# A change to a kernel

A Trainium2 kernel in Tile. Each change is traced through the code before it is run; then its result is given, and at the end why.

## The inputs

From the reference program:

~~~python
D_MODEL = 1024
BATCH = 1
SEQ = 256
DEPTH = 2
N_EVEN = (DEPTH + 1) // 2
N_ODD = DEPTH // 2
D_FF = 2816
EPS = 1e-6
ROPE_THETA = 500000.0
HEAD_DIM = 64
ROT_DIM = HEAD_DIM // 4
Q_BLOCK = 128
NEG = -1e30
BIG = 1e30
LRU_WIDTH = D_MODEL // 2
LRU_BLOCKS = 8
LRU_BLOCK_DIM = LRU_WIDTH // LRU_BLOCKS
CONV_WIDTH = 4
LRU_C = 8.0
MOBA_HEADS = (D_MODEL // 2) // HEAD_DIM
MOBA_WIDTH = MOBA_HEADS * HEAD_DIM
MOBA_BLOCK = 256
MOBA_TOPK = 3
IN0_WIDTH = 2 * LRU_WIDTH + 3 * MOBA_WIDTH
MIX0_WIDTH = LRU_WIDTH + MOBA_WIDTH
NSA_HEADS = D_MODEL // HEAD_DIM
NSA_KV_GROUPS = 2
NSA_HPG = NSA_HEADS // NSA_KV_GROUPS
CMP_LEN = 32
CMP_STRIDE = 16
SEL_BLOCK = 64
SEL_TOPK = 16
WINDOW = 512
CMP_HIDDEN = 128
NSA_QD = NSA_HEADS * HEAD_DIM
NSA_KVD = NSA_KV_GROUPS * HEAD_DIM
IN1_WIDTH = NSA_QD + 6 * NSA_KVD + 3 * NSA_HEADS
MIX1_WIDTH = NSA_QD
kernel_name = "hybrid_lru_moba_nsa_macaron_adaln"
_drawn_inputs = setup_inputs
def setup_inputs(seed: int = 0) -> dict:
    key = jax.random.key(seed)
    ks = jax.random.split(key, 24)
    f32 = jnp.float32
    D = D_MODEL
    def nrm(k, shape, s):
        return s * jax.random.normal(k, shape, f32)
    a8 = jax.random.uniform(ks[14], (N_EVEN, LRU_WIDTH), f32, 0.9, 0.999)
    sig = a8 ** (1.0 / LRU_C)
    return {
        "x": nrm(ks[0], (BATCH, SEQ, D), 1.0),
        "c": nrm(ks[1], (BATCH, D), 1.0),
        "mod_w": nrm(ks[2], (DEPTH, D, 9 * D), 0.5 * D ** -0.5),
        "mod_b": nrm(ks[3], (DEPTH, 9 * D), 0.02),
        "norm_g": 1.0 + nrm(ks[4], (DEPTH, 3, D), 0.05),
        "ffn_w1": nrm(ks[5], (DEPTH, 2, D, 2 * D_FF), D ** -0.5),
        "ffn_w2": nrm(ks[6], (DEPTH, 2, D_FF, D), D_FF ** -0.5),
        "mix0_in_w": nrm(ks[7], (N_EVEN, D, IN0_WIDTH), D ** -0.5),
        "lru_conv_w": nrm(ks[8], (N_EVEN, CONV_WIDTH, LRU_WIDTH), CONV_WIDTH ** -0.5),
        "lru_conv_b": nrm(ks[9], (N_EVEN, LRU_WIDTH), 0.02),
        "lru_wa": nrm(ks[10], (N_EVEN, LRU_BLOCKS, LRU_BLOCK_DIM, LRU_BLOCK_DIM), LRU_BLOCK_DIM ** -0.5),
        "lru_ba": nrm(ks[11], (N_EVEN, LRU_BLOCKS, LRU_BLOCK_DIM), 0.02),
        "lru_wx": nrm(ks[12], (N_EVEN, LRU_BLOCKS, LRU_BLOCK_DIM, LRU_BLOCK_DIM), LRU_BLOCK_DIM ** -0.5),
        "lru_bx": nrm(ks[13], (N_EVEN, LRU_BLOCKS, LRU_BLOCK_DIM), 0.02),
        "lru_lambda": jnp.log(sig) - jnp.log1p(-sig),
        "mix0_out_w": nrm(ks[15], (N_EVEN, MIX0_WIDTH, D), MIX0_WIDTH ** -0.5),
        "mix1_in_w": nrm(ks[16], (N_ODD, D, IN1_WIDTH), D ** -0.5),
        "cmp_pos": nrm(ks[17], (N_ODD, 2, CMP_LEN, HEAD_DIM), 0.1),
        "cmp_w1": nrm(ks[18], (N_ODD, 2, CMP_LEN * HEAD_DIM, CMP_HIDDEN), (CMP_LEN * HEAD_DIM) ** -0.5),
        "cmp_w2": nrm(ks[19], (N_ODD, 2, CMP_HIDDEN, HEAD_DIM), CMP_HIDDEN ** -0.5),
        "mix1_out_w": nrm(ks[20], (N_ODD, MIX1_WIDTH, D), MIX1_WIDTH ** -0.5),
        "final_norm_g": 1.0 + nrm(ks[21], (D,), 0.05),
    }
def setup_inputs(seed=0):
    import zlib
    import numpy as np
    out = dict(_drawn_inputs(seed))
    spreads = {}
    factors = {'norm_g': 2.819, 'lru_conv_b': 4.719, 'lru_ba': 8.0, 'lru_bx': 8.0, 'cmp_pos': 7.337}
    for name, (base, spread) in spreads.items():
        noise = np.random.default_rng([zlib.crc32(name.encode()), seed]).standard_normal(out[name].shape)
        drawn = base * np.exp(spread * noise) if base else spread * noise
        out[name] = __import__('jax').numpy.asarray(drawn.astype(out[name].dtype))
    for name, factor in factors.items():
        out[name] = (out[name] * factor).astype(out[name].dtype)
    return out
~~~

## The kernel

This version passes the check below. Parts that the changes do not touch are left out, as marked.

~~~python
from contextlib import ExitStack
import numpy as np
import concourse.bass as bass
import concourse.tile as tile
from concourse import mybir
from concourse._compat import with_exitstack
F32 = mybir.dt.float32
F32R = mybir.dt.float32r
BF16 = mybir.dt.bfloat16
ACTF = mybir.ActivationFunctionType
ALU = mybir.AluOpType
AX = mybir.AxisListType
P = 128
D = 1024
KD = 8
S = 256
NFF = 22
EPS = 1e-6
NEG = -1e30
RAW_BUFS = 7
SPL_BUFS = 7
XTRA = 5
HEAD = 6
CST = dict(ident=(0, 128), tri=(128, 256), rot=(384, 128), ropec=(512, 256), ropes=(768, 256),
           cmask=(1024, 32), valid=(1056, 2), vsel=(1058, 512))
NCST = 1570
PRM = dict(ng=(0, 48), fg=(48, 8), mb=(56, 144), cw=(200, 16), cb=(216, 4), ba=(220, 4), bx=(224, 4),
           lam=(228, 4), pos=(232, 32))
NPRM = 264
def ffn_order(head):
    seq = []
    for j in range(head):
        seq += [("a", j), ("b", j)]
    for j in range(head - 2):
        seq.append(("o", j))
    for j in range(head, NFF):
        seq += [("a", j), ("b", j)] + [("o", q) for q in o_after(head, j)]
    return seq + [("o", NFF - 2), ("o", NFF - 1)]
def o_after(head, j):
    if head > 2 or j > 4:
        return [j - 2]
    return [[], [0], [1, 2]][j - 2]
class Stream:
    def __init__(self, nc, pool, junk, cond, wst, mst, modraw, items, halved):
        self.halved = halved
        self.nc, self.pool, self.junk, self.cond = nc, pool, junk, cond
        self.wst, self.mst, self.modraw = wst, mst, modraw
        self.items = items
        self.dma_ptr = 0
        self.ptr = 0
        self.raw = {}
        self.split = {}
        self.n_free = 0
        self.done_m = set()
    def issue(self):
        while self.dma_ptr < len(self.items) and self.dma_ptr - self.ptr < RAW_BUFS:
            kind, i = self.items[self.dma_ptr]
            t = self.pool.tile([P, 1024], F32, tag="raw", name="raw", bufs=RAW_BUFS)
            self.nc.sync.dma_start(out=t, in_=(self.wst if kind == "w" else self.mst)[i])
            self.raw[self.dma_ptr] = t
            self.dma_ptr += 1
    def step(self):
        nc = self.nc
        if self.ptr >= len(self.items):
            return False
        kind, i = self.items[self.ptr]
        raw = self.raw.pop(self.ptr)
        if kind == "w":
            pool, bufs = self.extra if i in range(SPL_BUFS, SPL_BUFS + XTRA) else (self.pool, SPL_BUFS)
            h = pool.tile([P, 1024], F32R, tag="wh", name="wh", bufs=bufs)
            l = pool.tile([P, 1024], F32R, tag="wl", name="wl", bufs=bufs)
            nc.scalar.activation(out=h, in_=raw, func=ACTF.Copy)
            n = 2 if i in self.halved else 1
            for o in range(0, 1024, 1024 // n):
                cols = slice(o, o + 1024 // n)
                nc.vector.tensor_tensor(out=l[:, cols], in0=raw[:, cols], in1=h.bitcast(F32)[:, cols],
                                        op=ALU.subtract)
            self.split[i] = (h, l)
        else:
            nc.vector.scalar_tensor_tensor(
                out=self.junk, in0=raw, scalar=1.0, in1=self.cond, op0=ALU.mult, op1=ALU.mult,
                accum_out=self.modraw[i // 8][:, i % 8:i % 8 + 1])
            self.done_m.add(i)
        self.ptr += 1
        self.issue()
        return True
    def need(self, i):
        while i not in self.split:
            assert self.step(), "stream blocked"
        return self.split[i]
    def need_m(self, i):
        while i not in self.done_m:
            assert self.step(), "stream blocked"
    def free(self, i):
        assert i == self.n_free
        del self.split[i]
        self.n_free += 1
@with_exitstack
def hybrid_trunk_kernel(ctx: ExitStack, tc: tile.TileContext, xT, c, wst, mst, prm_d, cst_d, wab_d, cw1_d, cw2_d,
                        out_d, n0, n1):
    nc = tc.nc
    V, A, PE, G = nc.vector, nc.scalar, nc.tensor, nc.gpsimd
    const = ctx.enter_context(tc.tile_pool(name="const", bufs=1))
    wp = ctx.enter_context(tc.tile_pool(name="wp", bufs=1))
    tmp = ctx.enter_context(tc.tile_pool(name="tmp", bufs=2))
    accp = ctx.enter_context(tc.tile_pool(name="accp", bufs=2, space=bass.MemoryType.PSUM))
# ... lines 107 to 110 left out
    def banks_for(name, n, n_y):
        banks4.close()
        psq["ps"] = banks4.enter_context(tc.tile_pool(name=name, bufs=n, space=bass.MemoryType.PSUM))
        if n_y:
            psq["y"] = banks4.enter_context(tc.tile_pool(name=name + "y", bufs=n_y, space=bass.MemoryType.PSUM))
    def banks_std():
        banks4.close()
        upper.close()
        psq["ob"] = upper.enter_context(tc.tile_pool(name="accq", bufs=2, space=bass.MemoryType.PSUM))
        banks_for("psp", 4, 0)
    def banks_att():
        banks4.close()
        upper.close()
        pool = banks4.enter_context(tc.tile_pool(name="att", bufs=1, space=bass.MemoryType.PSUM))
        def bank(tag, n):
            return pool.tile([P, n, 512] if n > 1 else [P, 512], F32, tag=tag, name=tag)
        return bank
    banks_std()
    def ps():
        return psq["ps"].tile([P, 512], F32, tag="ps", name="ps")
    def ybank():
        return psq["y"].tile([P, 512], F32, tag="y", name="y")
    def oa():
        return accp.tile([P, 512], F32, tag="oa", name="oa")
    def ob():
        return psq["ob"].tile([P, 512], F32, tag="ob", name="ob")
    def mm(out, lhsT, rhs, start, stop=False):
        PE.matmul(out, lhsT, rhs, start=start, stop=stop, skip_group_check=True)
    def mm3(out, a, b, start, stop=False):
        mm(out, a[0], b[0], start)
        mm(out, a[0], b[1], False)
        mm(out, a[1], b[0], False, stop)
    def move(out, in_):
        nc.sync.dma_start(out=out.bitcast(F32), in_=in_.bitcast(F32))
    def split(h, l, src):
        A.activation(out=h, in_=src, func=ACTF.Copy)
        V.tensor_tensor(out=l, in0=src, in1=h.bitcast(F32), op=ALU.subtract)
    def at(w, k):
        return w[0][:, k * P:(k + 1) * P], w[1][:, k * P:(k + 1) * P]
    prm = const.tile([P, NPRM], F32, name="prm")
    nc.sync.dma_start(out=prm, in_=prm_d)
    cond = const.tile([P, D], F32, name="cond")
    nc.sync.dma_start(out=cond[0:1], in_=c.partition_broadcast(1))
    x = const.tile([P, KD, S], F32, name="x")
    nc.sync.dma_start(out=x, in_=xT)
    cst = const.tile([P, NCST], F32, name="cst")
    def C(name):
        o, n = CST[name]
        return cst[:, o:o + n]
    def PR(name):
        o, n = PRM[name]
        return prm[:, o:o + n]
    junk = const.tile([P, D], BF16, name="junk")
    modraw = [const.tile([P, 8], F32, name=f"modraw{i}") for i in range(18)]
    modv = [const.tile([P, 8], F32, name=f"modv{i}") for i in range(18)]
    HH = const.tile([P, KD, S + 2], F32R, name="HH")
    HL = const.tile([P, KD, S + 2], F32R, name="HL")
    G.memset(HH[:, :, S + 1:S + 2].bitcast(F32), 0.0)
    G.memset(HL[:, :, S + 1:S + 2].bitcast(F32), 0.0)
    ones = const.tile([P, P], F32, name="ones")
    G.memset(ones, 1.0)
    over_d = const.tile([P, 1], F32, name="over_d")
    G.memset(over_d, 1.0 / D)
    epst = const.tile([P, 1], F32, name="epst")
    G.memset(epst, EPS)
    dummy = const.tile([P, 1], F32, name="dummy")
    def hk(k, w=S):
        return HH[:, k, 0:w], HL[:, k, 0:w]
    def in_order():
        return tc.manual_schedule(engines={nc.tensor.engine, nc.vector.engine, nc.scalar.engine})
    def preload(func, after):
        A.activation(out=dummy, in_=after, func=func, scale=0.0, bias=epst)
    nf0, nf = len(ffn_order(HEAD)), len(ffn_order(2))
    base = {}
    off = 0
# ... lines 186 to 188 left out
    def weave(w0, nw, ms, lead, tail):
        out, mi = [], 0
        for q in range(nw):
            out.append(("w", w0 + q))
            want = 0 if q < lead else -(-len(ms) * (q + 1 - lead) // (nw - lead - tail))
            while mi < min(want, len(ms)):
                out.append(("m", ms[mi]))
                mi += 1
        return out
# ... lines 198 to 209 left out
    st = Stream(nc, wp, junk, cond, wst, mst, modraw, items, halved)
# ... lines 211 to 214 left out
    sp8 = const.tile([P, 4], F32, name="sp8")
    nsp8 = const.tile([P, 4], F32, name="nsp8")
    sp_t = const.tile([P, 6, 4], F32, name="sp_t")
# ... lines 218 to 242 left out
    def mod_chunk(n):
        if n not in made:
            made.add(n)
            for i in range(8 * n, 8 * n + 8):
                st.need_m(i)
            V.tensor_tensor(out=modv[n], in0=modraw[n], in1=PR("mb")[:, 8 * n:8 * n + 8], op=ALU.add)
        return modv[n]
    def gain(l, i, k0=0, k1=KD):
        o = 8 * (3 * l + i)
        return PR("ng")[:, o + k0:o + k1]
    cache = {}
    def params(l, i):
        if (l, i) not in cache:
            a = const.tile([P, 8], F32, name=f"amp{l}{i}")
            V.scalar_tensor_tensor(out=a, in0=mod_chunk(9 * l + 3 * i + 1), scalar=1.0, in1=gain(l, i),
                                   op0=ALU.add, op1=ALU.mult)
            cache[l, i] = a, mod_chunk(9 * l + 3 * i)
        return cache[l, i]
    def gate_of(l, i):
        if ("g", l, i) not in cache:
            g = mod_chunk(9 * l + 3 * i + 2)
            if i != 1:
                h = const.tile([P, 8], F32, name=f"hg{l}{i}")
                V.tensor_scalar(out=h, in0=g, scalar1=0.5, scalar2=None, op0=ALU.mult)
                g = h
            cache["g", l, i] = g
        return cache["g", l, i]
    class Stats:
        def __init__(self):
            self.s = tmp.tile([P, 2 * S], F32, tag="sqs", name="sqs", bufs=1)
            self.f = self.s[:, 0:S]
            self.sq = [None] * 4
        def square(self, b, ds=None):
            if self.sq[b] is None:
                self.sq[b] = tmp.tile([P, 2 * S], F32, tag="sq", name="sq", bufs=4)
            if ds is None:
                A.activation(out=self.sq[b], in_=x[:, 2 * b:2 * b + 2].rearrange("p k t -> p (k t)"),
                             func=ACTF.Square)
            else:
                for d in ds:
                    o = d % 2 * S
                    A.activation(out=self.sq[b][:, o:o + S], in_=x[:, d], func=ACTF.Square)
        def add(self, b):
            V.tensor_tensor(out=self.s, in0=self.sq[0] if b == 1 else self.s, in1=self.sq[b], op=ALU.add)
        def fold(self):
            V.tensor_tensor(out=self.f, in0=self.s[:, 0:S], in1=self.s[:, S:2 * S], op=ALU.add)
        def add_half(self, b, h):
            V.tensor_tensor(out=self.f, in0=self.f, in1=self.sq[b][:, h * S:(h + 1) * S], op=ALU.add)
        def sums(self):
            self.bank = ob()
            for t in range(2):
                mm(self.bank[:, t:t + 1], self.f[:, t * P:(t + 1) * P], over_d, t == 0, t == 1)
        def root(self):
            rt, rs = [tmp.tile([P, 2], F32, tag=t, name=t) for t in ("rt", "rs")]
            A.activation(out=rt, in_=self.bank[:, 0:2], func=ACTF.Sqrt, bias=epst)
            V.reciprocal(out=rs, in_=rt)
            return rs
        def spread(self):
            rs = self.root()
            self.dg = tmp.tile([P, S], F32, tag="t", name="dg", bufs=3)
            for t in range(2):
                V.tensor_scalar(out=self.dg[:, t * P:(t + 1) * P], in0=ident, scalar1=rs[:, t:t + 1], scalar2=None,
                                op0=ALU.mult)
        def bcast(self):
            mm(self.bank[:, S:2 * S], ones, self.dg, False, True)
            rbs = tmp.tile([P, S], F32, tag="rbs", name="rbs", bufs=1)
            A.activation(out=rbs, in_=self.bank[:, S:2 * S], func=ACTF.Copy)
            return rbs
    def update(d, accs, gate):
        V.scalar_tensor_tensor(out=x[:, d], in0=accs[d // 2][:, d % 2 * S:d % 2 * S + S], scalar=gate[:, d:d + 1],
                               in1=x[:, d], op0=ALU.mult, op1=ALU.add)
    def transition(prev, amp, shift, p0, lag):
        steps, accs, gate, after = prev
# ... lines 316 to 320 left out
        def group(k):
            for q in range(4):
                mm3(banks[q][:, 0:S + 2], at(ws[q], k), hk(k, S + 2), k == 0, k == KD - 1)
        def high(d):
            A.activation(out=HH[:, d, 0:S], in_=x[:, d], func=ACTF.Identity, scale=amp[:, d:d + 1])
        def low(d):
            V.scalar_tensor_tensor(out=HL[:, d, 0:S], in0=x[:, d], scalar=amp[:, d:d + 1],
                                   in1=HH[:, d, 0:S].bitcast(F32), op0=ALU.mult, op1=ALU.subtract)
        def pair(b):
            steps[b]()
            update(2 * b, accs, gate)
            update(2 * b + 1, accs, gate)
            if b == 3:
                sts.square(b)
            high(2 * b)
            high(2 * b + 1)
            if b < 3:
                sts.square(b)
# ... lines 339 to 354 left out
        for _ in range(4):
# ... lines 356 to 370 left out
    def make_h(ks, rbs, amp, shift, hook=None):
        ts = {}
        def low(k):
            V.scalar_tensor_tensor(out=HL[:, k, 0:S], in0=ts.pop(k), scalar=shift[:, k:k + 1],
                                   in1=HH[:, k, 0:S].bitcast(F32), op0=ALU.add, op1=ALU.subtract)
        for k in ks:
            t = ts[k] = tmp.tile([P, S], F32, tag="t", name="t", bufs=3)
# ... lines 378 to 384 left out
    def ffn(name, l, i, prev):
        p0 = base[name]
        head = HEAD if prev is None else 2
        idx = {key: p0 + q for q, key in enumerate(ffn_order(head))}
        fp = tc.tile_pool(name=f"ffn{name}", bufs=4)
# ... lines 390 to 392 left out
        def finish(j, sa, in1):
            g = pool.tile([P, S], F32, tag="g", name="g", bufs=2)
            in1(g, sa)
            gh = pool.tile([P, S], F32R, tag="gh", name="gh", bufs=HEAD)
            gl = pool.tile([P, S], F32R, tag="gl", name="gl", bufs=HEAD)
            split(gh, gl, g)
            gs[j] = (gh, gl)
        def evac(j, bank):
            s = pool.tile([P, S], F32, tag="s", name="s", bufs=2)
            A.activation(out=s, in_=bank[:, 0:S], func=ACTF.Silu)
            finish(j, s, lambda g, s: V.tensor_tensor(out=g, in0=s, in1=bank[:, S:2 * S], op=ALU.mult))
        def o_tile(j, d):
            if j == 0 and d % 2 == 0:
                accs[d // 2] = oa() if d < 4 else ob()
            mm3(accs[d // 2][:, d % 2 * S:d % 2 * S + S], at(st.need(idx["o", j]), d), gs[j],
                j == 0 and d % 2 == 0, j == NFF - 1)
        def o_all(j):
            for d in range(KD):
                o_tile(j, d)
            st.free(idx["o", j])
            del gs[j]
        def w1(j, half, k, bank):
            mm3(bank[:, half * S:(half + 1) * S], at(st.need(idx["ab"[half], j]), k), hk(k),
                half == 0 and k == 0, k == KD - 1)
        if prev is None:
# ... lines 418 to 429 left out
            amp = const.tile([P, 8], F32, name="amp00")
            shift = modv[0]
            made.update((0, 1))
            extra = tc.tile_pool(name="extra", bufs=1)
# ... lines 434 to 461 left out
        else:
            amp, shift = params(l, i)
            parts = {}
            def load(j):
                ba, bb = banks[2 * j], banks[2 * j + 1]
                ta = pool.tile([P, S], F32, tag="ta", name="ta", bufs=2)
                tb = pool.tile([P, S], F32, tag="tb", name="tb", bufs=2)
                sab = pool.tile([P, 2], F32, tag="sab", name="sab", bufs=2)
                V.tensor_tensor(out=ta, in0=ba[:, 0:S], in1=rbs, op=ALU.mult)
                A.activation(out=sab[:, 0:1], in_=ba[:, S:S + 1], func=ACTF.Copy)
                V.tensor_tensor(out=tb, in0=bb[:, 0:S], in1=rbs, op=ALU.mult)
                A.activation(out=sab[:, 1:2], in_=bb[:, S:S + 1], func=ACTF.Copy)
                s = pool.tile([P, S], F32, tag="s", name="s", bufs=2)
                A.activation(out=s, in_=ta, func=ACTF.Silu, bias=sab[:, 0:1])
                parts[j] = tb, sab, s
            def gated(j):
                tb, sab, s = parts.pop(j)
                g = pool.tile([P, S], F32, tag="g", name="g", bufs=2)
                V.scalar_tensor_tensor(out=g, in0=tb, scalar=sab[:, 1:2], in1=s, op0=ALU.add, op1=ALU.mult)
                gh = pool.tile([P, S], F32R, tag="gh", name="gh", bufs=HEAD)
                gl = pool.tile([P, S], F32R, tag="gl", name="gl", bufs=HEAD)
                A.activation(out=gh, in_=g, func=ACTF.Copy)
                gs[j] = (gh, gl)
                return lambda: V.tensor_tensor(out=gl, in0=g, in1=gh.bitcast(F32), op=ALU.subtract)
# ... lines 486 to 488 left out
                def hook(k):
                    if k == 2:
                        preload(ACTF.Silu, rbs[:, 0:1])
                    if k == 4:
                        load(0)
# ... lines 494 to 522 left out
        def step(b):
            for d in (2 * b, 2 * b + 1):
                o_tile(NFF - 2, d)
                o_tile(NFF - 1, d)
            if b == 3:
                st.free(idx["o", NFF - 2])
                st.free(idx["o", NFF - 1])
                fp.__exit__(None, None, None)
        return [lambda b=b: step(b) for b in range(4)], accs, gate, gs[NFF - 1][0][:, 0:1].bitcast(F32)
    def attention(jobs, ap, filler):
        n = len(jobs)
        state = {}
        def scores(t):
            if jobs[t]["scores"] is None:
                return
            for n, parts in enumerate(jobs[t]["scores"]()):
                nm = ap.tile([P, 2], F32, tag="nm", name="nm", bufs=4)
                p = ap.tile([P, 3 * P], F32, tag="p", name="p", bufs=4)
                for s, o, w, c in ((parts[0], 0, P, 0), (parts[1], P, 2 * P, 1)):
                    V.tensor_tensor_reduce(p[:, o:o + w], s, tri[:, 2 * P - w:2 * P], -1.0, 3.0e38,
                                           ALU.add, ALU.min, nm[:, c:c + 1])
                sm = ap.tile([P, 2], F32, tag="sm", name="sm", bufs=4)
                state[t + n] = (nm, p, sm)
        def exps(t):
            nm, p, sm = state[t]
            for o, w, c in ((0, P, 0), (P, 2 * P, 1)):
                A.activation(out=p[:, o:o + w], in_=p[:, o:o + w], func=ACTF.Exp, scale=-1.0, bias=nm[:, c:c + 1],
                             accum_out=sm[:, c:c + 1])
        def norm(t):
            nm, p, sm = state[t]
            V.reciprocal(out=sm, in_=sm)
            if jobs[t]["gate"] is not None:
                V.tensor_tensor(out=sm, in0=sm, in1=jobs[t]["gate"], op=ALU.mult)
            for o, w, c in ((0, P, 0), (P, 2 * P, 1)):
                V.tensor_scalar(out=p[:, o:o + w], in0=p[:, o:o + w], scalar1=sm[:, c:c + 1], scalar2=None,
                                op0=ALU.mult)
        def trans(t):
            nm, p, sm = state.pop(t)
            pt = ps()
            for b in range(3):
                PE.transpose(pt[:, b * P:(b + 1) * P], p[:, b * P:(b + 1) * P], ident)
            th = ap.tile([P, 3 * P], F32, tag="pt", name="pt", bufs=3)
            if n > 16 and t % 6 == 0:
                V.tensor_copy(out=th, in_=pt[:, 0:3 * P])
            else:
                A.activation(out=th, in_=pt[:, 0:3 * P], func=ACTF.Copy)
            state[t] = th
        def pv(t):
            th = state.pop(t)
            jb = jobs[t]
            y = jb["y"]()
            mm(y[:, 0:S], jb["v"](0), th[:, 0:2 * P], jb["first"])
            mm(y[:, P:S], jb["v"](1), th[:, 2 * P:3 * P], False, jb["last"])
            if jb["done"] is not None:
                jb["done"]()
# ... lines 578 to 589 left out
    def rope(z, ap, rp):
        mm(rp[:, 0:S], C("rot"), z, True, True)
        t1 = ap.tile([P, S], F32, tag="rp1", name="rp1", bufs=1)
        t2 = ap.tile([P, S], F32, tag="rp2", name="rp2", bufs=1)
        V.tensor_tensor(out=t1, in0=z, in1=C("ropec"), op=ALU.mult)
        V.tensor_tensor(out=t2, in0=rp[:, 0:S], in1=C("ropes"), op=ALU.mult)
        V.tensor_tensor(out=t1, in0=t1, in1=t2, op=ALU.add)
        return t1
    def gather(z, q):
        for e in range(2):
            nc.sync.dma_start(out=z[64 * e:64 * e + 64], in_=q[64 * e:64 * e + 16].rearrange("p i t -> p (i t)"))
    def scatter(q, z):
        for e in range(2):
            nc.sync.dma_start(out=q[64 * e:64 * e + 16].rearrange("p i t -> p (i t)"), in_=z[64 * e:64 * e + 64])
    def proj(idx, out, between=()):
        w = st.need(idx)
        for k in range(KD):
            mm3(out, at(w, k), hk(k), k == 0, k == KD - 1)
            if k < len(between):
                between[k]()
        st.free(idx)
    def proj2(i0, i1, o0, o1):
        w = [st.need(i0), st.need(i1)]
        for k in range(KD):
            for o, wq in zip((o0, o1), w):
                mm3(o, at(wq, k), hk(k), k == 0, k == KD - 1)
        st.free(i0)
        st.free(i1)
    class OutProj:
        def __init__(self, p0, pool, bufs):
            self.p0, self.pool, self.bufs = p0, pool, bufs
            self.y = {}
            self.accs = [None] * 4
            self.todo = []
        def one(self, k, d):
            b = d // 2
            if self.accs[b] is None:
                self.accs[b] = oa() if b < 2 else ob()
            mm3(self.accs[b][:, d % 2 * S:d % 2 * S + S], at(st.need(self.p0 + k), d),
                self.y[k], k == 0 and d % 2 == 0, k == KD - 1)
            if d == KD - 1:
                st.free(self.p0 + k)
        def ready(self, k, src):
            self.y[k] = [self.pool.tile([P, S], F32R, tag=t, name=t, bufs=self.bufs) for t in ("yh", "yl")]
            split(*self.y[k], src)
            self.todo += [(k, d) for d in range(KD)]
        def some(self, n):
            while n > 0 and self.todo and self.todo[0][0] != KD - 1:
                self.one(*self.todo.pop(0))
                n -= 1
        def step(self, b):
            if b == 0:
                self.some(100)
            for d in (2 * b, 2 * b + 1):
                self.one(KD - 1, d)
    def mixer0(prev):
        amp, shift = params(0, 1)
        p0 = base["m0"]
# ... lines 648 to 651 left out
        mp_ = tc.tile_pool(name="m0", bufs=1)
        mp = mp_.__enter__()
        op = OutProj(p0 + 20, mp, 6)
        qf = [mp.tile([P, 4, S], F32, name=f"qf{w}") for w in range(2)]
        vp = mp.tile([P, 2, 4, 192], F32, name="vp")
        G.memset(vp[:, :, :, 64:128], 0.0)
        with tc.tile_pool(name="lru", bufs=1) as lp:
            wab = lp.tile([P, 4, 2, P], F32, name="wab")
            nc.sync.dma_start(out=wab, in_=wab_d)
            xc = lp.tile([P, 4, S], F32, name="xc")
            rg = lp.tile([P, 4, S], F32, name="rg")
            ig = lp.tile([P, 4, S], F32, name="ig")
            aa = lp.tile([P, 4, S], F32, name="aa")
            th = lp.tile([P, 4, S], F32, name="th")
            sb = lp.tile([P, 4], F32, name="sb")
            z = [lp.tile([P, S], F32, name=f"z{w}") for w in range(2)]
            side = []
            def drain(budget):
                while side and budget > 0:
                    cost, f = side.pop(0)
                    f()
                    budget -= cost
            def unrope(w):
                scatter(qf[w], rope(z[w], lp, ob()))
            def q_part(t):
                V.tensor_tensor(out=aa[:, t], in0=qb[t][:, 0:S], in1=rbs, op=ALU.mult)
                V.tensor_copy(out=sb[:, t:t + 1], in_=qb[t][:, S:S + 1])
            def q_done(t):
                V.tensor_scalar(out=qf[0][:, t], in0=aa[:, t], scalar1=sb[:, t:t + 1], scalar2=0.125, op0=ALU.add,
                                op1=ALU.mult)
                if t == 3:
                    gather(z[0], qf[0])
            def conv(t, src):
                w = PR("cw")[:, 4 * t:4 * t + 4]
                A.activation(out=xc[:, t], in_=src, func=ACTF.Identity, scale=w[:, 3:4], bias=PR("cb")[:, t:t + 1])
                for s in (1, 2, 3):
                    V.scalar_tensor_tensor(out=xc[:, t, s:S], in0=src[:, 0:S - s], scalar=w[:, 3 - s:4 - s],
                                           in1=xc[:, t, s:S], op0=ALU.mult, op1=ALU.add)
            def gates(t):
                b = ob()
                mm(b[:, 0:S], wab[:, t, 0], xc[:, t], True, True)
                mm(b[:, S:2 * S], wab[:, t, 1], xc[:, t], False, True)
                A.activation(out=rg[:, t], in_=b[:, 0:S], func=ACTF.Sigmoid, bias=PR("ba")[:, t:t + 1])
                A.activation(out=ig[:, t], in_=b[:, S:2 * S], func=ACTF.Sigmoid, bias=PR("bx")[:, t:t + 1])
            def decay(t):
                A.activation(out=aa[:, t], in_=rg[:, t], func=ACTF.Exp, scale=nsp8[:, t:t + 1])
                A.activation(out=th[:, t], in_=rg[:, t], func=ACTF.Tanh, scale=sp8[:, t:t + 1])
                A.activation(out=rg[:, t], in_=aa[:, t], func=ACTF.Square)
                V.scalar_tensor_tensor(out=th[:, t], in0=rg[:, t], scalar=1.0, in1=th[:, t], op0=ALU.add, op1=ALU.mult)
                V.tensor_tensor(out=ig[:, t], in0=ig[:, t], in1=xc[:, t], op=ALU.mult)
            def drive(t):
                A.activation(out=th[:, t:t + 2], in_=th[:, t:t + 2], func=ACTF.Sqrt)
                V.tensor_tensor(out=ig[:, t:t + 2], in0=ig[:, t:t + 2], in1=th[:, t:t + 2], op=ALU.mult)
            def scan(t):
                V.tensor_tensor_scan(rg[:, t], aa[:, t], ig[:, t], 0.0, ALU.mult, ALU.add)
            def x_done(t, bank):
                A.activation(out=th[:, t], in_=bank[:, 0:S], func=ACTF.Copy)
                side.append((1.2, lambda: conv(t, th[:, t])))
# ... lines 710 to 762 left out
        ap_ = tc.tile_pool(name="att0", bufs=2)
        ap = ap_.__enter__()
        jobs = []
        cur = {}
        for hd in range(8):
            i, e = hd // 2, hd % 2
            rows = slice(64 * e, 64 * e + 64)
            def ytile(i=i, e=e):
                if e == 0:
                    cur[i] = ybank()
                return cur[i]
            def done(i=i):
                b = cur.pop(i)
                op.ready(4 + i, b[:, 0:S])
            def scores(i=i, rows=rows):
                s = ps()
                q, k = qf[0][rows, i], qf[1][rows, i]
                mm(s[:, 0:P], q[:, 0:P], k[:, 0:P], True, True)
                mm(s[:, P:3 * P], q[:, P:2 * P], k, False, True)
                return [(s[:, 0:P], s[:, P:3 * P])]
            jobs.append(dict(scores=scores,
                             v=lambda kt, i=i, e=e: vp[:, kt, i, 64 * e:64 * e + P],
                             y=ytile, first=e == 0, last=e == 1, gate=None, done=done if e == 1 else None))
        def filler(t):
            op.some(5 if t < 6 else 4)
        banks_for("att0", 3, 1)
        attention(jobs, ap, filler)
        gate = gate_of(0, 1)
        params(0, 2)
        def step(b):
            op.step(b)
            if b == 3:
                ap_.__exit__(None, None, None)
                mp_.__exit__(None, None, None)
                banks_for("psp", 4, 0)
        return [lambda b=b: step(b) for b in range(4)], op.accs, gate, op.y[KD - 1][0][:, 0:1].bitcast(F32)
    def mixer1(prev):
        amp, shift = params(1, 1)
        p0 = base["m1"]
        with in_order():
            banks, rbs = transition(prev, amp, shift, p0, 3)
            make_h(range(KD), rbs, amp, shift)
            st.need(p0 + 6)
        mp_ = tc.tile_pool(name="m1", bufs=1)
        mp = mp_.__enter__()
        qf = [mp.tile([P, 4, S], F32, name=f"nqf{w}") for w in range(2)]
        qr = [mp.tile([P, 4, S], F32, name=f"nqr{w}") for w in range(2)]
        kf = mp.tile([P, 2, S], F32, name="kf")
        vp = mp.tile([P, 2, 2, P], F32, name="nvp")
        gts = mp.tile([P, 2, 48], F32, name="gts")
        kbd = mp.tile([P, 32], F32, name="kbd")
        G.memset(kbd, 0.0)
        vb4 = mp.tile([P, 4, P], F32, name="vb4")
        pc = [mp.tile([P, 2 * P], F32, name=f"pc{w}") for w in range(2)]
        cw2 = mp.tile([P, 2, P], F32, name="cw2")
        zk = mp.tile([P, S], F32, name="zk")
        zq = [mp.tile([P, S], F32, name=f"zq{w}") for w in range(2)]
        hid = [mp.tile([P, 2, 16], F32, name=f"hid{w}") for w in range(2)]
        identb = mp.tile([P, P], BF16, name="identb")
        maskb = mp.tile([P, 2, P], BF16, name="maskb")
# ... lines 823 to 826 left out
        def do_q(i, b):
            w = i // 4
            A.activation(out=qf[w][:, i % 4], in_=b, func=ACTF.Copy, scale=-0.125)
            if i % 4 == 3:
                gather(zq[w], qf[w])
                for e in range(2):
                    rows = slice(64 * e + 16, 64 * e + 64)
                    nc.sync.dma_start(out=qr[w][rows], in_=qf[w][rows])
        def rope_q(w, pool, bank):
            scatter(qr[w], rope(zq[w], pool, bank))
        with tc.tile_pool(name="cmp", bufs=1) as cp:
            cw1 = cp.tile([P, 2, 16, P], F32, name="cw1")
            nc.sync.dma_start(out=cw1, in_=cw1_d)
            m = cp.tile([P, 4, S], F32, name="m")
            sb = cp.tile([P, 4], F32, name="sb")
            kc = cp.tile([P, 2, S], F32, name="kc")
            b0, b1 = oa(), oa()
            proj2(p0 + 4, p0 + 5, b0[:, 0:S], b1[:, 0:S])
            for q in range(4):
                V.tensor_tensor(out=m[:, q], in0=banks[q][:, 0:S], in1=rbs, op=ALU.mult)
                V.tensor_copy(out=sb[:, q:q + 1], in_=banks[q][:, S:S + 1])
                A.activation(out=kc[:, q] if q < 2 else kf[:, q - 2], in_=m[:, q], func=ACTF.Identity,
                             bias=sb[:, q:q + 1])
            for w in range(2):
# ... lines 851 to 853 left out
            kx = cp.tile([P, 2, S], F32, name="kx")
# ... lines 855 to 863 left out
            for i in (2, 3):
                b = oa()
                proj(p0 + 4 + i, b[:, 0:S])
                do_q(i, b[:, 0:S])
            x2 = []
            for w in range(2):
                t = cp.tile([P, 16, 2, 15], F32, name=f"x2{w}")
                pos = PR("pos")[:, 16 * w:16 * w + 16]
                for half in range(2):
                    rows = slice(64 * half, 64 * half + 64)
                    for g in range(2):
                        a = (kc if g == half else kx)[rows, w]
                        src = bass.AP(tensor=a.tensor, offset=a.offset + half,
                                      ap=[list(a.ap[0]), [2, 16], [16, 15]])
                        V.tensor_tensor(out=t[rows, :, g, :], in0=src,
                                        in1=pos[rows].unsqueeze(2).to_broadcast([64, 16, 15]), op=ALU.add)
# ... lines 880 to 884 left out
            def hidden(w, q):
                o = hb[w][:, 0:32].rearrange("p (g c) -> p g c", g=2)[:, :, 0:15]
                for n in (2 * q, 2 * q + 1):
                    mm(o, cw1[:, w, n], x2[w][:, n], n == 0, n == 15)
            vb = [ps(), ps()]
            for q in range(3):
                wh, wl = st.need(p0 + 8 + q)
                for k in range(3 * q, min(3 * q + 3, KD)):
                    sl = slice((k - 3 * q) * 304, (k - 3 * q) * 304 + 304)
# ... lines 894 to 902 left out
                if q == 0:
                    rope_q(0, cp, ob())
            for t in range(2):
                A.activation(out=gts[:, t], in_=vb[t][:, 256:304], func=ACTF.Sigmoid)
# ... lines 907 to 912 left out
        ap_ = tc.tile_pool(name="att1", bufs=2)
        ap = ap_.__enter__()
        scb = {}
        def cmp_scores(i, bank=None):
            w = i // 4
            if bank is not None:
                scb[w] = bank
            for t in range(2):
                c = t * P + 32 * (i % 4)
                mm(scb[w][:, c:c + 32], qf[w][:, i % 4, t * P:(t + 1) * P], kbd, i % 4 == 0 and t == 0, i % 4 == 3)
        def cmp_soft(w):
            sc = ap.tile([P, 2, 8, 16], F32, tag="sc", name="sc", bufs=1)
            sc16 = sc.rearrange("p t h c -> p (t h) c")
            cm = C("cmask").rearrange("p (t c) -> p t c", t=2)
            V.tensor_tensor(out=sc, in0=scb[w][:, 0:2 * P].rearrange("p (t h c) -> p t h c", t=2, h=8),
                            in1=cm.unsqueeze(2).to_broadcast([P, 2, 8, 16]), op=ALU.add)
            nmx = ap.tile([P, 16], F32, tag="cnm", name="cnm", bufs=2)
            V.tensor_reduce(out=nmx, in_=sc16, axis=AX.X, op=ALU.max)
            V.tensor_tensor(out=sc16, in0=sc16, in1=nmx.unsqueeze(2).to_broadcast([P, 16, 16]), op=ALU.subtract)
            A.activation(out=sc, in_=sc, func=ACTF.Exp)
            sm = ap.tile([P, 16], F32, tag="csm", name="csm", bufs=2)
            V.tensor_reduce(out=sm, in_=sc16, axis=AX.X, op=ALU.add)
# ... lines 935 to 940 left out
            V.tensor_tensor(out=sc16, in0=sc16, in1=sm.unsqueeze(2).to_broadcast([P, 16, 16]), op=ALU.mult)
            return sc
        def cmp_trans(w, sc, bank):
            scf = sc.rearrange("p t h c -> p (t h c)")
            for t in range(2):
                PE.transpose(bank[:, t * P:t * P + P], scf[:, t * P:t * P + P], ident)
            A.activation(out=pc[w], in_=bank[:, 0:2 * P], func=ACTF.Copy)
# ... lines 948 to 952 left out
        hid4 = ap.tile([P, 4, 32], F32, name="hid4", bufs=1)
# ... lines 954 to 959 left out
        V.tensor_tensor(out=vb4, in0=bv[:, 0:P].unsqueeze(1).to_broadcast([P, 4, P]),
                        in1=C("vsel").rearrange("p (a d) -> p a d", a=4), op=ALU.mult)
        sc0 = cmp_soft(0)
        att = banks_att()
        late = {}
        def q_step(i, k):
            if k == 0:
                late["b"] = oa()
                late["w"] = st.need(p0 + 7 + i)
                st.need(p0 + 8 + i)
            b = late["b"][:, 0:S]
            mm3(b, at(late["w"], k), hk(k), k == 0, k == KD - 1)
            if k == KD - 1:
                st.free(p0 + 7 + i)
                do_q(i, b)
        def soft1():
            late["sc"] = cmp_soft(1)
        def cmp1():
            b = oa()
            for i in range(4, 8):
                cmp_scores(i, b if i == 4 else None)
        y, accs = {}, [None] * 4
        wo = p0 + 15
        PIECES = [(0, 0), (1, 0), (0, 1), (1, 1), (2, 0), (2, 1), (3, 0), (3, 1)]
        def out_step(b, k):
            i = PIECES.index((b, k // 4))
            w = st.need(wo + i)
            if accs[b] is None:
                accs[b] = oa() if b < 2 else ob()
            for d in range(2):
                c = k % 4 * 256 + d * P
                mm3(accs[b][:, d * S:d * S + S], (w[0][:, c:c + P], w[1][:, c:c + P]), y[k], k == 0 and d == 0,
                    k == KD - 1)
            if k % 4 == 3:
                st.free(wo + i)
        todo = [(1, None, lambda i=i, k=k: q_step(i, k)) for i in range(4, 8) for k in range(KD)]
        todo += [(1, None, lambda: rope_q(1, ap, oa())), (2, None, cmp1), (0, None, soft1)]
        outs = [(2, k, lambda b=b, k=k: out_step(b, k)) for k0 in (0, 4) for k in range(k0, k0 + 4) for b in range(2)]
        todo += [(1, None, lambda: cmp_trans(1, late["sc"], oa()))] + outs
        def filler(n):
            while todo and n > 0 and (todo[0][1] is None or todo[0][1] in y):
                cost, _, f = todo.pop(0)
                f()
                n -= cost
        def scores(u, t):
            s = att("s%d" % t, 2)
            q = qr[u // 4][:, u % 4, t * P:(t + 1) * P]
            for g in range(2):
                rows = slice(64 * g, 64 * g + 64)
                o = s[:, g, 0:2 * P * (t + 1)].rearrange("p (b k) -> p b k", b=2)
                if t == 0:
                    mm(o, q[rows], kf[rows, :, 0:P], True)
                else:
                    mm(s[:, g], q[rows], kf[rows].rearrange("p b k -> p (b k)"), True)
            for g in range(2):
                o = s[:, g, 0:2 * P * (t + 1)].rearrange("p (b k) -> p b k", b=2)[:, :, t * P:(t + 1) * P]
                mm(o, identb, maskb, False, True)
            return s
        units = [{} for _ in range(KD)]
        def score(u, t):
            s = units[u]["s", t] = scores(u, t)
            nm = units[u]["nm", t] = ap.tile([P, 2, 2], F32, tag=f"nm{t}", name="nm", bufs=2)
            V.tensor_reduce(out=nm, in_=s[:, :, 0:2 * P * (t + 1)].rearrange("p g (b k) -> p g b k", b=2), axis=AX.X,
                            op=ALU.min)
        def exps(u, t):
            s, nm = units[u].pop(("s", t)), units[u].pop(("nm", t))
            if t == 0:
                units[u]["sm"] = ap.tile([P, 2, 2, 2], F32, tag="sm", name="sm", bufs=2)
            n = P * (t + 1)
            p = units[u]["p", t] = ap.tile([P, 4, n], F32, tag=f"p{t}", name="p", bufs=2)
            for g in range(2):
                for br in range(2):
                    A.activation(out=p[:, 2 * g + br], in_=s[:, g, br * n:br * n + n], func=ACTF.Exp, scale=-1.0,
                                 bias=nm[:, g, br:br + 1], accum_out=units[u]["sm"][:, t, g, br:br + 1])
        def weights(u):
            sm = units[u]["sm"]
            V.reciprocal(out=sm, in_=sm)
            for t in range(2):
                gt = gts[:, t].rearrange("p (g i c) -> p g i c", g=2, c=3)[:, :, u, 1:3]
                V.tensor_tensor(out=sm[:, t], in0=sm[:, t], in1=gt, op=ALU.mult)
        def norm(u, t):
            p, n = units[u]["p", t], P * (t + 1)
            sm = units[u]["sm"][:, t].rearrange("p g b -> p (g b)")
            V.tensor_tensor(out=p, in0=p, in1=sm.unsqueeze(2).to_broadcast([P, 4, n]), op=ALU.mult)
        def turn(u, part):
            if part == 0:
                units[u]["th"] = ap.tile([P, 4, 3, P], F32, tag="th", name="th", bufs=1)
            p = units[u]["p", min(part, 1)]
            o = P if part == 2 else 0
            pt = att("pt", 1)
            for c in range(4):
                PE.transpose(pt[:, c * P:(c + 1) * P], p[:, c, o:o + P], ident)
            src = pt.rearrange("p (c t) -> p c t", c=4)
            if part == 0:
                A.activation(out=units[u]["th"][:, :, part], in_=src, func=ACTF.Copy)
            else:
                V.tensor_copy(out=units[u]["th"][:, :, part], in_=src)
        def values(u):
            th, b = units[u]["th"], att("y", 1)
            mm(b[:, 0:S], vb4[:, u % 4], pc[u // 4], True)
            for br in range(2):
                for kt in range(2):
                    for g in range(2):
                        rows = slice(64 * g, 64 * g + 64)
                        rhs = th[:, 2 * g + br, 0:2].rearrange("p a t -> p (a t)") if kt == 0 else th[:, 2 * g + br, 2]
                        mm(b[rows, kt * P:S], vp[:, kt, br, rows], rhs, False, br == 1 and kt == 1)
            yy = [ap.tile([P, S], F32R, tag=t, name=t, bufs=KD) for t in ("yh", "yl")]
            split(*yy, b[:, 0:S])
            y[u] = yy
            units[u].clear()
        score(0, 0)
        exps(0, 0)
        score(0, 1)
        cmp_trans(0, sc0, att("pt", 1))
        filler(8)
        for u in range(KD):
            more = 1 if u < 3 else 0
            exps(u, 1)
            if u + 1 < KD:
                score(u + 1, 0)
            filler(3 + more)
            weights(u)
            norm(u, 0)
            if u + 1 < KD:
                exps(u + 1, 0)
                score(u + 1, 1)
            turn(u, 0)
            filler(2 + more)
            norm(u, 1)
            turn(u, 1)
            turn(u, 2)
            filler(3 + more)
            values(u)
        gate = gate_of(1, 1)
        params(1, 2)
        banks_std()
        def step(b):
            if b == 0:
                filler(100)
                assert not todo
            if b > 1:
                for k in range(KD):
                    out_step(b, k)
            if b == 3:
                ap_.__exit__(None, None, None)
                mp_.__exit__(None, None, None)
        return [lambda b=b: step(b) for b in range(4)], accs, gate, y[KD - 1][0][:, 0:1].bitcast(F32)
    r = ffn("f00", 0, 0, None)
    r = mixer0(r)
# ... lines 1109 to 1111 left out
    steps, accs, gate, after = ffn("f11", 1, 2, r)
    sts = Stats()
    with in_order():
        raw = [wp.tile([P, D], F32, tag="raw", name="raw", bufs=RAW_BUFS) for _ in range(4)]
        xg = [raw[d // 4][:, d % 4 * S:d % 4 * S + S] for d in range(KD)]
        o = raw[2:]
        pt = {}
        def scaled(d):
            V.tensor_scalar(out=xg[d], in0=x[:, d], scalar1=PR("fg")[:, d:d + 1], scalar2=None, op0=ALU.mult)
        def turned(d):
            for t in range(2):
                if d % 4 == 0:
                    pt[t, d // 4] = ps()
                c = d % 4 * P
                PE.transpose(pt[t, d // 4][:, c:c + P], xg[d][:, t * P:(t + 1) * P], ident)
        preload(ACTF.Sqrt, after)
        for b in range(4):
# ... lines 1129 to 1149 left out
        for t, h in ((0, 0), (0, 1), (1, 0), (1, 1)):
            cols = slice(512 * h, 512 * h + 512)
            if t == 0:
                V.tensor_scalar(out=o[t][:, cols], in0=pt[t, h], scalar1=rs[:, t:t + 1], scalar2=None, op0=ALU.mult)
            else:
                A.activation(out=o[t][:, cols], in_=pt[t, h], func=ACTF.Copy, scale=rs[:, t:t + 1])
            (nc.sync if t == 0 else nc.scalar).dma_start(out=out_d[t * P:(t + 1) * P, cols], in_=o[t][:, cols])
def _cols(w):
    n = w.shape[1] // P
    return w.reshape(KD, P, n, P).transpose(2, 1, 0, 3).reshape(n, P, KD * P)
def _ffn_pieces(w1, w2, head):
    ab = _cols(w1)
    o = w2.reshape(NFF, P, D)
    pick = {"a": ab[:NFF], "b": ab[NFF:], "o": o}
    return [pick[kind][j] for kind, j in ffn_order(head)]
def _percol(v):
    return v.reshape(-1, P).T
def _constants():
    cst = np.zeros((P, NCST), np.float32)
    def put(name, a):
        o, n = CST[name]
        cst[:, o:o + n] = a.reshape(P, n)
# ... lines 1172 to 1196 left out
def _layout(i):
# ... lines 1198 to 1208 left out
    for n in range(3):
        t = tok[3 * n:3 * n + 3]
        tp[n, :, :304 * len(t)] = t.transpose(1, 0, 2).reshape(P, -1)
    ow = f["mix1_out_w"][0].reshape(2, 8, 64, D).transpose(1, 0, 2, 3).reshape(D, D)
    qt = list(_cols(q))
# ... lines 1214 to 1220 left out
    def put(name, a):
        o, n = PRM[name]
        prm[:, o:o + n] = a.reshape(P, n)
# ... lines 1224 to 1239 left out
    arrays = dict(
# ... lines 1241 to 1244 left out
        prm=prm, cst=_constants(), wab=wab, cw1=cw1, cw2=cw2)
    return {k: np.ascontiguousarray(v) for k, v in arrays.items()}, len(p_m0), len(p_m1)
def kernel(**inputs):
    import concourse.bacc as _bacc
    from concourse.bass_utils import run_bass_kernel_spmd as _run
    arrays, n0, n1 = _layout(inputs)
    nc = _bacc.Bacc("TRN2", target_bir_lowering=False, num_devices=1)
    args = [nc.dram_tensor(k, a.shape, mybir.dt.from_np(a.dtype), kind="ExternalInput").ap()
            for k, a in arrays.items()]
    args.append(nc.dram_tensor("out", (S, D), F32, kind="ExternalOutput").ap())
    with tile.TileContext(nc) as tc:
        hybrid_trunk_kernel(tc, *args, n0, n1)
    r = _run(nc, [arrays], core_ids=[0])
    return np.asarray(r.results[0]["out"]).reshape(1, S, D)
~~~

## The check

Each version is built for the chip and then run in the instruction-level simulator with its race detector on. The run must end, and the outputs must be finite and agree with the reference within bounds. A version can fail by a data race, a semaphore race, a deadlock, NaN or inf, wrong values, a read of memory that it has not written, or a refusal by the build. The simulator fills memory that was never written with NaN and refuses most reads of bytes that still belong to an earlier tile. Tile gives a tile its slot at its first write; tiles of one tag take their slots in the order in which the code first writes them, while other ready work may be reordered; a deadlock over slots is found when the kernel is built.

## Change 1, to the kernel above

~~~diff
--- before.py
+++ after.py
@@ -50,7 +50,6 @@
         self.ptr = 0
         self.raw = {}
         self.split = {}
-        self.n_free = 0
         self.done_m = set()
     def issue(self):
         while self.dma_ptr < len(self.items) and self.dma_ptr - self.ptr < RAW_BUFS:
@@ -92,9 +91,7 @@
         while i not in self.done_m:
             assert self.step(), "stream blocked"
     def free(self, i):
-        assert i == self.n_free
         del self.split[i]
-        self.n_free += 1
 @with_exitstack
 def hybrid_trunk_kernel(ctx: ExitStack, tc: tile.TileContext, xT, c, wst, mst, prm_d, cst_d, wab_d, cw1_d, cw2_d,
                         out_d, n0, n1):
@@ -966,7 +963,6 @@
             if k == 0:
                 late["b"] = oa()
                 late["w"] = st.need(p0 + 7 + i)
-                st.need(p0 + 8 + i)
             b = late["b"][:, 0:S]
             mm3(b, at(late["w"], k), hk(k), k == 0, k == KD - 1)
             if k == KD - 1:
@@ -992,15 +988,6 @@
                     k == KD - 1)
             if k % 4 == 3:
                 st.free(wo + i)
-        todo = [(1, None, lambda i=i, k=k: q_step(i, k)) for i in range(4, 8) for k in range(KD)]
-        todo += [(1, None, lambda: rope_q(1, ap, oa())), (2, None, cmp1), (0, None, soft1)]
-        outs = [(2, k, lambda b=b, k=k: out_step(b, k)) for k0 in (0, 4) for k in range(k0, k0 + 4) for b in range(2)]
-        todo += [(1, None, lambda: cmp_trans(1, late["sc"], oa()))] + outs
-        def filler(n):
-            while todo and n > 0 and (todo[0][1] is None or todo[0][1] in y):
-                cost, _, f = todo.pop(0)
-                f()
-                n -= cost
         def scores(u, t):
             s = att("s%d" % t, 2)
             q = qr[u // 4][:, u % 4, t * P:(t + 1) * P]
@@ -1067,38 +1054,56 @@
             split(*yy, b[:, 0:S])
             y[u] = yy
             units[u].clear()
-        score(0, 0)
-        exps(0, 0)
-        score(0, 1)
-        cmp_trans(0, sc0, att("pt", 1))
-        filler(8)
-        for u in range(KD):
-            more = 1 if u < 3 else 0
-            exps(u, 1)
-            if u + 1 < KD:
-                score(u + 1, 0)
-            filler(3 + more)
-            weights(u)
-            norm(u, 0)
-            if u + 1 < KD:
-                exps(u + 1, 0)
-                score(u + 1, 1)
-            turn(u, 0)
-            filler(2 + more)
-            norm(u, 1)
-            turn(u, 1)
-            turn(u, 2)
-            filler(3 + more)
-            values(u)
+        qs = [lambda i=i, k=k: q_step(i, k) for i in range(4, 8) for k in range(KD)]
+        def o(b, k):
+            return lambda: out_step(b, k)
+        between = [qs[0:14], qs[14:24], qs[24:32] + [o(0, 0)], [lambda: rope_q(1, ap, oa()), o(0, 1), cmp1, soft1],
+                   [o(1, 0), o(1, 1), o(0, 2), o(1, 2), lambda: cmp_trans(1, late["sc"], att("pt", 1))]]
+        between += [[o(0, k), o(1, k)] for k in range(3, 7)]
+        ahead = [2, 3, 5, 5, 5, 7, 7, 8, 8]
+        with in_order():
+            st.need(p0 + 12)
+            cmp_trans(0, sc0, att("pt", 1))
+            for u in range(KD + 1):
+                jobs = between[u]
+                n = len(jobs)
+                parts = [jobs[:n // 3], jobs[n // 3:2 * n // 3], jobs[2 * n // 3:]]
+                def fill(part):
+                    for f in parts[part]:
+                        f()
+                if u < KD:
+                    score(u, 0)
+                if u > 0:
+                    turn(u - 1, 0)
+                if u < KD:
+                    exps(u, 0)
+                    score(u, 1)
+                if u > 0:
+                    turn(u - 1, 1)
+                if u < KD:
+                    exps(u, 1)
+                fill(0)
+                if u > 0:
+                    turn(u - 1, 2)
+                fill(1)
+                st.need(p0 + 11 + ahead[u])
+                if u < KD:
+                    weights(u)
+                    norm(u, 0)
+                    norm(u, 1)
+                if u > 0:
+                    values(u - 1)
+                fill(2)
+            banks_std()
+            for k in range(4):
+                out_step(2, k)
         gate = gate_of(1, 1)
         params(1, 2)
-        banks_std()
         def step(b):
-            if b == 0:
-                filler(100)
-                assert not todo
-            if b > 1:
-                for k in range(KD):
+            if b < 2:
+                out_step(b, KD - 1)
+            else:
+                for k in range(4 if b == 2 else 0, KD):
                     out_step(b, k)
             if b == 3:
                 ap_.__exit__(None, None, None)
~~~

### Trace

1. Hunks in order.
   - `Stream`: `n_free` and `assert i == self.n_free` go. `free` now only deletes from `split`. Tags `wh`/`wl`.
   - `q_step`: `st.need(p0 + 8 + i)` goes.
   - The `todo`/`outs`/`filler` queue is removed.
   - The main loop is replaced by `between`, `ahead` and a skewed loop of nine trips inside `in_order()`. Touches PSUM tags `s0`, `s1`, `pt`, `y`, `oa`, and SBUF tags `p0`, `p1`, `nm*`, `sm`, `th`, `yh`/`yl`, `sc`, plus `pc`, `qr`.
   - `cmp_trans(1, ...)` moves from an `oa()` bank to `att("pt", 1)`.
   - `banks_std()` moves into the block, followed by `out_step(2, 0..3)`.
   - `step(b)`: b 0 and 1 run only k=7, b 2 runs k 4..7, b 3 runs k 0..7.

2. Does `free` without the assert lose a release? `free` issues no instruction. It only does `del self.split[i]`, and a slot is released after the tile's last accessor. The printed lines contain no other use of `n_free`. The assert had to go because piece 19 is now freed before 17 and 18.

3. Does every job find its piece? Pieces relative to p0: `q_step` i=4..7 uses 11..14. `wo` = 15, so (0,0)=15, (1,0)=16, (0,1)=17, (1,1)=18, (2,0)=19, (2,1)=20, (3,0)=21, (3,1)=22.
   - Before the loop: need 12.
   - u=0: 14 jobs split 4/5/5. Piece 11 ends in `fill(1)`, need 13, then piece 12.
   - u=1: 10 jobs split 3/3/4. Piece 12 ends, piece 13 runs whole, need 14.
   - u=2: 9 jobs. Piece 14 runs, with need 16 before its last two jobs, and `fill(2)` ends with `o(0, 0)` on piece 15.
   - u=5: `fill(1)` runs `o(0,3)`, need 18, `fill(2)` runs `o(1,3)`, so 15 and 16 are freed.
   - u=7: need 19.

   `need` would step the stream by itself anyway, so the removed prefetch affects timing only.

4. Can a split in the fixed order wait on a reader that comes later? That needs more than seven live pieces. At u=5 the live ones are 15..18. At u=7 they are 17, 18, 19. At the end 19 is finished and 17, 18 remain. Seven slots suffice.

5. `gate_of` and `params` call `need_m`, which may step weight pieces too; the weave calls are left out. The old queue stopped with both k=7 jobs pending, since `y[7]` appears after its last `filler`. It therefore also held 17 and 18 there, and 19 as well once stepped. The new version holds 17 and 18, with 19 already read. After step 0 the old version held 19..22 and the new one 18, 20, 21, 22: the same number. After step 1 the new one holds one fewer. Hidden parts of `transition` therefore meet no higher count than before.

6. Is `y[k]` present before each `out_step`? `values(u - 1)` runs in trip u before `fill(2)`.
   - `o(0,0)` in `fill(2)` of u=2: `y[0]` came at u=1.
   - `o(0,1)` in `fill(1)` of u=3: `y[1]` came at u=2.
   - `o(0,2)`, `o(1,2)` at u=4: `y[2]` came at u=3.
   - Pairs k=3..6 at u=5..8: `y[k]` came one trip earlier.
   - `out_step(2, 0..3)` follows the loop.

   `between` has 5+4=9 entries and `ahead` has 9, matching `KD + 1`.

7. Are sums complete? b=0: k 0,1,2 at u=2,3,4, then 3..6, then 7 in `step`. b=1: k 0,1,2 at u=4, 3..6, then 7. b=2: 0..3 then 4..7. b=3: 0..7. Each once, with k=0 first. The start flag `k == 0 and d == 0` clears the bank once. The d=1 half then finds clear bits and overwrites, as the Trainium skill's PSUM page states for a matmul without `first_mm`. No other group writes that bank while it is open.

8. `oa` has two slots. Could three tiles be live? `late["b"]` for i=4..7 goes in turn, each read by `do_q`. `accs[0]` takes a slot at u=2 after job 31. At u=3 `rope_q` takes the other, and its reader is in `rope`. Then `cmp1` takes it, and `soft1` reads it at once. At u=4 `accs[1]` takes it for good. Nothing later asks for `oa`: `cmp_trans(1, ...)` now uses `pt`. Had it stayed on `oa()` after `accs[1]`, it would have blocked. The move closes that.

9. Att banks: `s0` 2, `s1` 2, `pt` 1, `y` 1, `accp` 2: eight banks. One slot per att tag. `score(u,0)` follows `exps(u-1,0)`, the last reader of `s0`; `score(u,1)` follows `exps(u-1,1)`. Each `turn` copies `pt` out before the next writer. `cmp_trans(1)` lies between `turn(3,2)` and `turn(4,0)` and its ACT copy follows directly. `y` is drained by `split` inside `values`. Every releasing read precedes its next writer in code order, so fixing three engines to code order forms no cycle.

10. The SBUF skew. `p1` of u-1 is read by `turn(u-1, 2)` after `exps(u, 1)` has written p1 of u: two tiles, `bufs=2`. `p0` likewise. `sm` and `nm` hold two. `th` has one slot: `turn(u-1,0)` follows `values(u-2)` in trip u-1. `yh`/`yl` have eight slots for eight units. `sc` has one: `sc0` is read by `cmp_trans(0)` before the loop, `soft1` writes at u=3 and `cmp_trans(1)` reads at u=4.

11. Does anything read before its data? `weights(u)` needs all of `sm`; both `exps(u,0)` and `exps(u,1)` come earlier in the trip. `turn(u-1, ...)` uses `p` normalised in the previous trip. `qr[1]` is first read by `score(4, 0)`; `do_q(7)` ends at u=2 and `rope_q(1)` runs in `fill(0)` of u=3. `cmp1` at u=3 reads `qf[1]`, complete at u=2. `pc[1]` is written at u=4 `fill(2)`, and `values(4)` reads it at u=5.

12. First trip: `u > 0` guards keep `turn` and `values` out. Last trip, u=8: no `score`, `exps` or `weights`; `turn(7, 0..2)` and `values(7)` remain, with `p` normalised at u=7. `fill` reads `parts` and is called within the same trip, so late binding does no harm. The function `o` is shadowed only by locals in nested functions.

13. `banks_std()` in the block closes the att pool after the last `values` and opens two `ob` and four `ps`: with `accp`, eight banks. `accs[2]` takes `ob()` only after the pool exists. Its first write waits for the old owners, all of whose readers are earlier. Pool closing under `in_order()` already happens, since `steps[b]()` runs inside `transition`, itself called under `in_order()`. `accs[3]` comes at step 3, as before.

14. Operands: no new instruction form appears. The transposes of `cmp_trans` into `pt` write fp32 at columns 0..255 and ACT evacuates them. DMAs in `do_q`, `gather` and `scatter` stay tracked accesses to `qf`, `zq`, `qr`. Tile sizes and pool contents are unchanged, so SBUF space does not grow.

15. Weighing. No fault was met. The riskiest new arrangement is single-slot PSUM tags and the two `oa` slots under a fixed three-engine order. It is closed by `cmp_trans(1, late["sc"], att("pt", 1))` standing in the list after the accumulators open. The remaining uncertainty is in the hidden weave and `transition`, where live counts do not exceed the earlier ones. The forecast is that the version passes.

Verdict before the run: it passes the check (chance of passing: 88 in 100).

### Result

The version passed the check.

## Why change 1 passed

A near version deadlocked:

~~~text
DeadlockException: Deadlock detected!
Tile oa_9696 (needed by I-9697, InstMatmult from kernel.py::135) is waiting for a slot of tag 'oa' (without tag= or offset=, a tile's tag is its name) of pool 'accp' (bufs=2); all of that tag's slots are held by oa_9644, oa_9651.
Tile raw_9897 (needed by I-9898, InstDMACopy from kernel.py::58) is waiting for a slot of tag 'raw' (without tag= or offset=, a tile's tag is its name) of pool 'wp' (bufs=7); all of that tag's slots are held by raw_9268, raw_9344, raw_9350, raw_9415, raw_9505, raw_9606, raw_9612.
If the tiles on a line above must be live at the same time, raise bufs= for their tag or give some of them another tag.
[cut]
~~~

From that version to this one:

~~~diff
--- before.py
+++ after.py
@@ -1056,9 +1056,9 @@
             units[u].clear()
         qs = [lambda i=i, k=k: q_step(i, k) for i in range(4, 8) for k in range(KD)]
-        def outs(k):
-            return [lambda b=b: out_step(b, k) for b in range(2)]
-        between = [qs[0:14], qs[14:24], qs[24:32] + outs(0), [lambda: rope_q(1, ap, oa())] + outs(1) + [cmp1],
-                   outs(2) + [soft1, lambda: cmp_trans(1, late["sc"], att("pt", 1))], outs(3), outs(4), outs(5),
-                   outs(6)]
+        def o(b, k):
+            return lambda: out_step(b, k)
+        between = [qs[0:14], qs[14:24], qs[24:32] + [o(0, 0)], [lambda: rope_q(1, ap, oa()), o(0, 1), cmp1, soft1],
+                   [o(1, 0), o(1, 1), o(0, 2), o(1, 2), lambda: cmp_trans(1, late["sc"], att("pt", 1))]]
+        between += [[o(0, k), o(1, k)] for k in range(3, 7)]
         ahead = [2, 3, 5, 5, 5, 7, 7, 8, 8]
         with in_order():
~~~

The tightest place is tag `oa` of pool `accp`, two slots. `accs[0]` holds one from `o(0, 0)` in trip 2, and `accs[1]` holds the other from its first `out_step`. Both stay held until the last updates. The late `rope_q` and `cmp1` also call `oa()`, so they must be issued while one slot is still free to turn over.

In this version trip 3 runs `[lambda: rope_q(1, ap, oa()), o(0, 1), cmp1, soft1]`, and `o(1, 0)` opens `accs[1]` only in trip 4. `rope` reads its bank, `cmp_soft` reads that of `cmp1`, and the slot then passes to `accs[1]`.

The near version put `outs(0)` in trip 2, opening both accumulators there. The message agrees: `oa_9644` and `oa_9651` hold the slots, seven ids apart, which fits one `out_step` of six matmuls between two tiles. `oa_9696`, needed by a matmul, is likely the rope bank. A slot comes free only after the updates that read the finished accumulators, and under `in_order()` the accumulator matmuls those updates need stand behind that matmul, so the cycle closes. The waiting `raw` load is likely a consequence of the stopped engines.

The rule comes from the message and the stated slot behaviour: a tag has `bufs` slots, taken at first write. The build found the deadlock, so no program reached a chip.

The trace in hindsight. The forecast was right. Step 8 decided it: it followed both `oa` slots and placed `accs[1]` in trip 4, after `soft1`.

Step 4 is false in "At u=5 the live ones are 15..18": `o(0, 3)` in `fill(1)` frees 15 before `st.need` reaches 18, so they are 16, 17 and 18.

Step 3 misplaces `need` calls, without harm. At u=0 `fill(1)` takes jobs 4 to 8, and job 8 is already `q_step(5, 0)` on piece 12, before the need of 13. At u=1 the need of 14 comes before the last four jobs of piece 13.

Step 10 is false in "`p0` likewise" as to the order: `turn(u - 1, 0)` reads `p0` of u-1 before `exps(u, 0)` writes that of u. Two slots suffice all the same.

Step 15 is false in "It is closed by `cmp_trans(1, late["sc"], att("pt", 1))`": the near version has that call and still deadlocked. The line that closes it is the list placing `o(1, 0)` after `cmp1` and `soft1`.

Step 5 leaned on the left-out weave and `transition`; the pass settles that doubt for the build.

To carry over. When accumulators that stay open share a PSUM tag with short-lived banks under a fixed engine order, list each tile's first write in order and check that every short-lived bank is written and read before the accumulator that takes the last slot, or comes after the updates that read a finished accumulator.
